# A change to a kernel

A Trainium2 kernel in Tile. Each change is traced through the code before it is run; then its result is given, and at the end why.

## The inputs

From the reference program:

~~~python
D_MODEL = 1024
BATCH = 1
SEQ = 1024
DEPTH = 2
CTX_LEN = 256
GRID_W = 64
EPS = 1e-6
N_MOD = 6
HEAD_DIM = 64
ATTN_WIDTH = D_MODEL // 2
N_HEADS = ATTN_WIDTH // HEAD_DIM
N_KV_HEADS = 2
Q_PER_KV = N_HEADS // N_KV_HEADS
ROPE_THETA = 10000.0
ATTN_BLOCK = 128
SSD_WIDTH = D_MODEL - ATTN_WIDTH
SSD_HEAD_DIM = 64
SSD_HEADS = SSD_WIDTH // SSD_HEAD_DIM
SSD_GROUPS = 2
HEADS_PER_GROUP = SSD_HEADS // SSD_GROUPS
D_STATE = 128
CONV_WIDTH = 5
SSD_CHUNK = 128
D_FF = -(-8 * D_MODEL // (3 * 256)) * 256
Q_DIM = N_HEADS * HEAD_DIM
KV_DIM = N_KV_HEADS * HEAD_DIM
BC_DIM = SSD_GROUPS * D_STATE
XBC_DIM = SSD_WIDTH + 2 * BC_DIM
IN_DIM = Q_DIM + 2 * KV_DIM + SSD_WIDTH + XBC_DIM + SSD_HEADS
IN_SPLITS = (Q_DIM, Q_DIM + KV_DIM, Q_DIM + 2 * KV_DIM, Q_DIM + 2 * KV_DIM + SSD_WIDTH,
             Q_DIM + 2 * KV_DIM + SSD_WIDTH + XBC_DIM)
kernel_name = 'hybrid_attn_ssd_dit_trunk'
_drawn_inputs = setup_inputs
def setup_inputs(seed: int = 0) -> dict:
    key = jax.random.key(seed)
    ks = jax.random.split(key, 24)
    f32 = jnp.float32
    L = DEPTH
    def nrm(k, shape, scale):
        return jax.random.normal(k, shape, f32) * scale
    def gain(k, shape):
        return 1.0 + 0.05 * jax.random.normal(k, shape, f32)
    dt0 = jnp.exp(jax.random.uniform(ks[14], (L, 2, SSD_HEADS), f32, math.log(1e-3), math.log(1e-1)))
    dt_bias = dt0 + jnp.log(-jnp.expm1(-dt0))
    a_log = jnp.log(jax.random.uniform(ks[15], (L, 2, SSD_HEADS), f32, 1.0, 16.0))
    nk = jax.random.split(ks[6], 4)
    return {
        'x': nrm(ks[0], (BATCH, SEQ, D_MODEL), 1.0),
        'c': nrm(ks[1], (BATCH, D_MODEL), 1.0),
        'ctx': nrm(ks[2], (BATCH, CTX_LEN, D_MODEL), 1.0),
        'c_ctx': nrm(ks[3], (D_MODEL,), 1.0),
        'w_mod': nrm(ks[4], (L, D_MODEL, N_MOD * D_MODEL), 0.5 * D_MODEL ** -0.5),
        'b_mod': nrm(ks[5], (L, N_MOD * D_MODEL), 0.02),
        'norm_mix_pre': gain(nk[0], (L, D_MODEL)),
        'norm_mix_post': gain(nk[1], (L, D_MODEL)),
        'norm_ffn_pre': gain(nk[2], (L, D_MODEL)),
        'norm_ffn_post': gain(nk[3], (L, D_MODEL)),
        'w_in': nrm(ks[10], (L, D_MODEL, IN_DIM), D_MODEL ** -0.5),
        'q_norm': gain(ks[11], (L, HEAD_DIM)),
        'k_norm': gain(ks[12], (L, HEAD_DIM)),
        'conv_w': nrm(ks[13], (L, CONV_WIDTH, XBC_DIM), CONV_WIDTH ** -0.5),
        'conv_b': nrm(ks[16], (L, XBC_DIM), 0.02),
        'dt_bias_fwd': dt_bias[:, 0],
        'dt_bias_bwd': dt_bias[:, 1],
        'a_log_fwd': a_log[:, 0],
        'a_log_bwd': a_log[:, 1],
        'd_skip': 1.0 + 0.1 * jax.random.normal(ks[17], (L, SSD_HEADS), f32),
        'ssd_norm': gain(ks[18], (L, SSD_WIDTH)),
        'w_out': nrm(ks[19], (L, D_MODEL, D_MODEL), D_MODEL ** -0.5),
        'w_gate': nrm(ks[20], (L, D_MODEL, D_FF), D_MODEL ** -0.5),
        'w_up': nrm(ks[21], (L, D_MODEL, D_FF), D_MODEL ** -0.5),
        'w_down': nrm(ks[22], (L, D_FF, D_MODEL), D_FF ** -0.5),
    }
def setup_inputs(seed=0):
    import zlib
    import numpy as np
    out = dict(_drawn_inputs(seed))
    spreads = {}
    factors = {'ctx': 5.034,
     'norm_ffn_post': 2.768,
     'q_norm': 8.0,
     'k_norm': 8.0,
     'conv_b': 5.386,
     'd_skip': 3.893,
     'ssd_norm': 2.801}
    for name, (base, spread) in spreads.items():
        noise = np.random.default_rng([zlib.crc32(name.encode()), seed]).standard_normal(out[name].shape)
        drawn = base * np.exp(spread * noise) if base else spread * noise
        out[name] = jnp.asarray(drawn.astype(out[name].dtype))
    for name, factor in factors.items():
        out[name] = (out[name] * factor).astype(out[name].dtype)
    return out
~~~

## The kernel

This version passes the check below. Parts that the changes do not touch are left out, as marked.

~~~python
# ... lines 1 to 3 stand in the diff
import concourse.bacc as bacc
import concourse.tile as tile
from concourse import mybir
F32 = mybir.dt.float32
F32R = mybir.dt.float32r
AF = mybir.ActivationFunctionType
ALU = mybir.AluOpType
AX = mybir.AxisListType
PSUM = bass.MemoryType.PSUM
DRAM = bass.MemoryType.DRAM
P = 128
D = 1024
KT = D // P
CTX = 256
LAT = 1024
TOK = CTX + LAT
NT = TOK // P
NCT = CTX // P
DEPTH = 2
NH = 8
HD = 64
DFF = 2816
NFF = DFF // P
EPS = 1e-6
ROWW = CTX + LAT + 6
XW = ROWW
# ... lines 30 to 39 stand in the diff
    tok = np.arange(LAT)
    row = (tok // 64).astype(np.float32)
    col = (tok % 64).astype(np.float32)
    ang = np.concatenate([row[:, None] * freqs, col[:, None] * freqs], axis=1).astype(np.float64)
    c, s = np.cos(ang).astype(np.float32), np.sin(ang).astype(np.float32)
    rope = np.concatenate([c, c, -s, s], axis=1)
    return np.ascontiguousarray(cst), np.ascontiguousarray(rope)
class Trunk:
    def __init__(self, nc, tc, es, I, out):
        self.nc, self.tc, self.es, self.I, self.out = nc, tc, es, I, out
        pool = lambda name, **kw: es.enter_context(tc.tile_pool(name=name, reuse_waits="tile", **kw))
        self.cst = pool("cst", bufs=1)
        self.raw = pool("raw", bufs=2)
        self.wr = pool("wr", bufs=5)
        self.big = pool("big", bufs=1)
        self.xp = pool("xp", bufs=5)
        self.s2p = pool("s2", bufs=7)
        self.sm = pool("sm", bufs=8)
# ... lines 58 to 68 stand in the diff
        self.junk = self.cst.tile([P, 512], F32, name="junk")
        self.mhalf = self.cst.tile([P, 16], F32, name="mhalf")
        nc.gpsimd.memset(self.mhalf, -0.5)
        d = lambda name, shape: self.dr.tile(shape, F32, name=name)
        self.mod_d = [d(f"mod{l}", [2, 6 * D]) for l in range(DEPTH)]
        self.x_d = [d(f"xs{i}", [TOK, D]) for i in range(2 * DEPTH)]
# ... lines 75 to 81 stand in the diff
        self.cols = {}
    def psw(self):
        return self.psm.tile([P, 512], F32, tag="w", bufs=5, name="ps_w")
    def pss(self):
        return self.psm.tile([P, 512], F32, tag="s", bufs=3, name="ps_s")
    def x(self, dt=F32, n=D):
        t = self.xp.tile([P, XW], F32, tag="x", name="xt")
        return t[:, :n] if dt is F32 else t[:, :n].bitcast(dt)
    def s2(self, dt=F32, n=512):
        t = self.s2p.tile([P, 512], F32, tag="s2", name="s2t")
        return t[:, :n] if dt is F32 else t[:, :n].bitcast(dt)
    def split(self, hi, lo, src, eng=None):
        self.nc.scalar.copy(hi, src)
        (eng or self.nc.vector).tensor_tensor(lo, src, hi.bitcast(F32), op=ALU.subtract)
    RING = 5
    def unit(self, parts, shape, dst=None):
        nc = self.nc
        n = int(np.prod(shape))
        r = self.raw.tile([P, 1024], F32, tag="raw", name="raw_t")
        rv = r[:, :n].rearrange("p (a b) -> p a b", a=shape[0])
        for sl, ap in parts:
            nc.sync.dma_start(rv[:, :, sl], ap)
        w = dst if dst is not None else self.wr.tile([P, 2, 1024], F32R, tag="w", name="w_t")
        self.split(w[:, 0, :n], w[:, 1, :n], r[:, :n], nc.gpsimd)
        return w[:, :, :n].rearrange("p s (a b) -> p s a b", a=shape[0])
    def plan(self):
        I = self.I
        seq = []
        kp = lambda w, a, b: w[:, a:b].rearrange("(k p) n -> p k n", p=P)
        def chunk(l, name, c0, n, extra=None):
            w = I["w_in"][l]
            for i in range(KT // 2):
                rows = w[i * 2 * P:(i + 1) * 2 * P]
                parts = [(slice(0, n), kp(rows, c0, c0 + n))]
                m = n
                if extra:
                    parts.append((slice(n, n + extra[1]), kp(rows, extra[0], extra[0] + extra[1])))
                    m = n + extra[1]
                seq.append(((l, name, i), parts, (2, m)))
        for l in range(DEPTH):
            for ct in range(8):
                c0 = 1280 + ct * P
# ... lines 124 to 140 left out
    def pump(self):
        while self.nemit < len(self.seq):
# ... lines 143 to 145 left out
            key, parts, shape = self.seq[i]
# ... lines 147 to 152 left out
    def mm3(self, out, st, mv, first, last):
        mm = self.nc.tensor.matmul
        mm(out, st[0], mv[0], start=first, stop=False)
        mm(out, st[0], mv[1], start=False, stop=False)
        mm(out, st[1], mv[0], start=False, stop=last)
    def rstd(self, ss, n, w=1):
        nc = self.nc
        r = self.sm.tile([P, 16], F32, tag="rstd", name="rstd_t")[:, :w]
        nc.gpsimd.tensor_scalar(r, ss, 1.0 / n, EPS, op0=ALU.mult, op1=ALU.add)
        nc.gpsimd.tensor_tensor(r, r, self.mhalf[:, :w], op=ALU.pow)
        return r
    def row_rstd(self, parts, n):
        nc = self.nc
        ss = self.sm.tile([P, 4], F32, tag="ss", name="ss_t")
        for i, a in enumerate(parts):
            nc.scalar.activation(self.junk[:, :a.shape[-1]], a, AF.Square, accum_out=ss[:, i:i + 1])
        if len(parts) == 2:
            nc.gpsimd.tensor_tensor(ss[:, 2:3], ss[:, 0:1], ss[:, 1:2], op=ALU.add)
            return self.rstd(ss[:, 2:3], n)
        return self.rstd(ss[:, 0:1], n)
    def silu_c(self):
        nc = self.nc
        ps = self.psw
        c16 = self.cst.tile([16, P], F32, name="c16")
        nc.sync.dma_start(c16[0:8], self.I["c"].rearrange("o (k p) -> (o k) p", p=P))
        nc.sync.dma_start(c16[8:16], self.I["c_ctx"].rearrange("(k p) -> k p", p=P))
        nc.scalar.activation(c16, c16, AF.Silu)
        t = ps()
        nc.tensor.transpose(t[:, 0:16], c16, self.ident[:16, :16])
# ... lines 182 to 233 stand in the diff
        s0 = 3 * which
        rows = self.s2(n=P)
        for i in range(2):
            for v in range(2):
                src = self.mod_d[l][v, (s0 + i) * D:(s0 + i + 1) * D].rearrange("(k p) -> k p", p=P)
                nc.sync.dma_start(rows[16 * i + 8 * v:16 * i + 8 * v + 8], src)
        w = self.I["norm_ffn_pre" if which else "norm_mix_pre"]
        nc.sync.dma_start(rows[32:40], w[l].rearrange("(k p) -> k p", p=P))
        t = ps()
        nc.tensor.transpose(t[:, 0:40], rows[0:40], self.ident[:40, :40])
        cc = self.cst.tile([P, 40], F32, name=f"cols{l}{which}")
        nc.vector.tensor_copy(cc, t[:, 0:40])
        for v in range(2):
            s = cc[:, 16 + 8 * v:24 + 8 * v]
            nc.vector.scalar_tensor_tensor(s, s, 1.0, cc[:, 32:40], op0=ALU.add, op1=ALU.mult)
        self.cols[l, which] = cc
    def prenorm(self, xs, dst, col0, l, which, v):
        nc = self.nc
        ps = self.psw
        cc = self.cols[l, which]
        n = len(xs) * P
        for a in xs:
            r = self.row_rstd([a[:, 0:512], a[:, 512:1024]], D)
            nc.gpsimd.tensor_scalar(a, a, r, 1.0, op0=ALU.mult, op1=ALU.mult)
        for k2 in range(0, KT, 2):
            t = ps()
            h = self.s2()
            for k in range(2):
                kt = k2 + k
                for j, a in enumerate(xs):
                    nc.tensor.transpose(t[:, k * n + j * P:k * n + (j + 1) * P], a[:, kt * P:(kt + 1) * P], self.ident)
            for k in range(2):
                kt = k2 + k
# ... lines 267 to 276 left out
    def hT_alloc(self, which):
        n = CTX if which == "hc" else 512
        return self.big.tile([P, KT, 2, n], F32R, tag=which, name=which)
# ... lines 280 to 286 left out
    def w_tok(self, l, name, m, tiles, proc, filler=None):
        for t in tiles:
            h, o = self.hslice(t)
            p = self.pss()
            for kt in range(KT):
                u = self.U[l, name, kt // 2]
                self.mm3(p[:, :m], (h[:, kt, 0, o:o + P], h[:, kt, 1, o:o + P]), (u[:, 0, kt % 2], u[:, 1, kt % 2]),
                         kt == 0, kt == KT - 1)
                if t == tiles[-1] and kt % 2:
                    self.free(l, name, kt // 2)
            proc(t, p)
            if filler:
                filler()
    def xbc(self, l, filler=None):
        nc, tc = self.nc, self.tc
        ps = self.psw
# ... lines 303 to 324 left out
        def conv(ct, row, ctx):
            o0 = 0 if ctx else 258
            n = ROWW - 4 - o0
            acc = self.x(n=n)
# ... lines 329 to 349 left out
        with tc.tile_pool(name=f"conv{l}", bufs=4, reuse_waits="tile") as self.convp:
# ... lines 351 to 367 left out
    def qk(self, l, t, p, nh, wname):
        nc = self.nc
        n = nh * HD
        pv = p.rearrange("p (h d) -> p h d", d=HD)
        sq = self.junk[:, :n]
        nc.scalar.activation(sq, p, AF.Square)
        ss = self.sm.tile([P, 8], F32, tag="ss8", name="ss8")[:, :nh]
        nc.vector.tensor_reduce(ss, sq.rearrange("p (h d) -> p h d", d=HD), axis=AX.X, op=ALU.add)
        r = self.rstd(ss, HD, nh)
        qn = self.s2(n=n)
        qv = qn.rearrange("p (h d) -> p h d", d=HD)
        nc.vector.tensor_tensor(qv, pv, r.unsqueeze(2).broadcast_to([P, nh, HD]), op=ALU.mult)
        w = self.qkw[l, wname]
        a = self.s2(n=n)
        av = a.rearrange("p (h d) -> p h d", d=HD)
        if t < NCT:
            nc.vector.tensor_tensor(av, qv, w[:, 0:HD].unsqueeze(1).broadcast_to([P, nh, HD]), op=ALU.mult)
            return av
        rt = self.sm.tile([P, 2 * HD], F32, tag="rope", bufs=2, name="rope_t")
        nc.sync.dma_start(rt, self.I["rope"][(t - NCT) * P:(t - NCT + 1) * P, :])
        nc.gpsimd.tensor_tensor(rt, rt, w, op=ALU.mult)
        nc.vector.tensor_tensor(av, qv, rt[:, 0:HD].unsqueeze(1).broadcast_to([P, nh, HD]), op=ALU.mult)
        b = self.s2(n=n)
        bv = b.rearrange("p (h s d) -> p h s d", s=2, d=32)
        sw = qn.rearrange("p (h s d) -> p h s d", s=2, d=32)
        tb = rt[:, HD:].rearrange("p (s d) -> p s d", d=32)
        for s in range(2):
            nc.vector.tensor_tensor(bv[:, :, s], sw[:, :, 1 - s], tb[:, s].unsqueeze(1).broadcast_to([P, nh, 32]), op=ALU.mult)
        nc.vector.tensor_tensor(a, a, b, op=ALU.add)
        return av
    def kv_proc(self, l, t, p):
# ... lines 399 to 413 stand in the diff
        st = self.x(F32R).rearrange("p (h c d) -> p h c d", c=2, d=HD)
        self.split(st[:, :, 0], st[:, :, 1], q)
        o = self.x(F32R)
        for g in range(2):
            pt = self.psw()
            for h in range(4):
# ... lines 420 to 429 stand in the diff
        for nm in ("q_norm", "k_norm"):
            w = self.cst.tile([P, 2 * HD], F32, tag=nm, name=f"{nm}{l}")
            a = self.I[nm][l:l + 1, :]
            nc.sync.dma_start(w[:, 0:64], a.broadcast_to([P, 64]))
            nc.sync.dma_start(w[:, 64:96], a[:, 32:64].broadcast_to([P, 32]))
            nc.sync.dma_start(w[:, 96:128], a[:, 0:32].broadcast_to([P, 32]))
            self.qkw[l, nm] = w
    def ssd_prep(self, l, kv):
        nc = self.nc
        ps = self.psw
        n = NT * 8
        bias = self.sm.tile([P, 16], F32, tag="dtb", bufs=2, name="dtbias")
        A = self.sm.tile([P, 16], F32, tag="dtA", bufs=2, name="dtA")
        self.dsk = kv.tile([P, 8], F32, name="dsk")
        nc.sync.dma_start(self.dsk, self.I["d_skip"][l:l + 1, :].broadcast_to([P, 8]))
        for d, nm in enumerate(("fwd", "bwd")):
            nc.sync.dma_start(bias[:, 8 * d:8 * d + 8], self.I["dt_bias_" + nm][l:l + 1, :].broadcast_to([P, 8]))
            nc.sync.dma_start(A[:, 8 * d:8 * d + 8], self.I["a_log_" + nm][l:l + 1, :].broadcast_to([P, 8]))
        nc.scalar.activation(A, A, AF.Exp)
        u, v, w = self.s2(n=2 * n), self.s2(n=2 * n), self.s2(n=2 * n)
        dt = self.dt = kv.tile([P, 2, NT, 8], F32, name="dt")
        dtf = dt[:].rearrange("p d t h -> p (d t h)")
        bb = lambda a, d: a[:, 8 * d:8 * d + 8].unsqueeze(1).broadcast_to([P, NT, 8])
        v4 = lambda a: a.rearrange("p (d t h) -> p d t h", d=2, h=8)
        for d in range(2):
            nc.vector.tensor_tensor(dt[:, d], self.dt_raw[:], bb(bias, d), op=ALU.add)
        nc.vector.scalar_tensor_tensor(u, dtf, -1.0, dtf, op0=ALU.mult, op1=ALU.max)
        nc.scalar.activation(u, u, AF.Exp, scale=-1.0)
        nc.vector.tensor_scalar(v, u, 2.0, None, op0=ALU.add)
        nc.vector.reciprocal(v, v)
        nc.vector.tensor_tensor(u, u, v, op=ALU.mult)
        nc.vector.tensor_tensor(v, u, u, op=ALU.mult)
        nc.vector.tensor_scalar(w, v, 1.0 / 17.0, 1.0 / 15.0, op0=ALU.mult, op1=ALU.add)
        for m in (13.0, 11.0, 9.0, 7.0, 5.0, 3.0, 1.0):
            nc.vector.tensor_tensor(w, w, v, op=ALU.mult)
            nc.vector.tensor_scalar(w, w, 1.0 / m, None, op0=ALU.add)
        nc.vector.scalar_tensor_tensor(w, u, 2.0, w, op0=ALU.mult, op1=ALU.mult)
        nc.vector.scalar_tensor_tensor(dtf, dtf, 0.0, w, op0=ALU.max, op1=ALU.add)
        for d in range(2):
            nc.vector.scalar_tensor_tensor(v4(u)[:, d], dt[:, d], -1.0, bb(A, d), op0=ALU.mult, op1=ALU.mult)
        ex = self.ex = kv.tile([P, 3, 2, NT, 8], F32, name="ex")
        exf = ex[:].rearrange("p a d t h -> p (a d t h)")
        p = ps()
        for i, m in enumerate((self.m_le, self.m_ge, self.m_gt, self.m_lt, self.ones, self.ones)):
            nc.tensor.matmul(p[:, i * n:(i + 1) * n], m, u[:, (i % 2) * n:(i % 2 + 1) * n], start=True, stop=True)
        nc.scalar.activation(exf, p[:, 0:6 * n], AF.Exp)
        nc.vector.tensor_tensor(ex[:, 1], ex[:, 1], dt[:], op=ALU.mult)
        nc.scalar.activation(v, u, AF.Exp)
        p = ps()
        for d in range(2):
            nc.tensor.transpose(p[:n, d * P:(d + 1) * P], v[:, d * n:(d + 1) * n], self.ident)
        e = self.s2(n=2 * P)
        nc.vector.tensor_copy(e[:n], p[:n, 0:2 * P])
        nc.vector.memset(e[:n, 0:1], 0.0)
# ... lines 484 to 489 stand in the diff
        hb8 = lambda a: a.unsqueeze(2).broadcast_to([P, 8, HD])
        v8 = lambda a: a.rearrange("p (h d) -> p h d", d=HD)
        need = lambda c: l == 0 or c >= NCT
        H = [None, None]
        zero = self.s2()
        nc.gpsimd.memset(zero, 0.0)
        for d in range(2):
            c0 = self.ORDER[d][0]
            if need(c0):
                nc.scalar.dma_start(self.h_d[l][c0, :, d], zero)
        for k in range(NT - 1):
            for d in range(2):
# ... lines 502 to 504 left out
                nc.vector.tensor_tensor(v8(xb[:, 0:512]), v8(xb[:, 0:512]), hb8(self.ex[:, 1, d, c]), op=ALU.mult)
                p = self.psw()
# ... lines 507 to 509 left out
                nxt = self.s2()
                if H[d] is None:
                    nc.scalar.copy(nxt, p)
                else:
                    nc.gpsimd.tensor_tensor(v8(nxt), v8(H[d]), hb8(self.ex[:, 2, d, c]), op=ALU.mult)
                    nc.vector.tensor_tensor(nxt, nxt, p, op=ALU.add)
                H[d] = nxt
# ... lines 517 to 554 stand in the diff
            for d in range(2):
                for g in range(2):
                    nc.tensor.matmul(pi[d][:, g * 256:(g + 1) * 256], bc[:, 2 + g], hin[:, d, g * 256:(g + 1) * 256], start=True, stop=True)
# ... lines 558 to 574 stand in the diff
            for k in range(4):
                nc.tensor.transpose(pt[:, k * P:(k + 1) * P], y[:, k * P:(k + 1) * P], self.ident)
            m = self.x(F32R).rearrange("p (k s n) -> p k s n", k=4, s=2)
# ... lines 578 to 588 stand in the diff
        w = self.x()
        nc.sync.dma_start(g, self.mod_d[l][v:v + 1, sec * D:(sec + 1) * D].broadcast_to([P, D]))
        nc.sync.dma_start(w, self.I[wname][l:l + 1, :].broadcast_to([P, D]))
        nc.gpsimd.tensor_tensor(g, g, w, op=ALU.mult)
        return g
    def postnorm(self, halves, acc, t, grow, src, dst, pool_add=False):
        nc = self.nc
        r = self.row_rstd(halves, D)
        xt = self.x()
        nc.sync.dma_start(xt, self.x_src(src, t))
        for i in range(2):
            s = slice(i * 512, (i + 1) * 512)
            nc.vector.scalar_tensor_tensor(acc[:, s], halves[i], r, grow[:, s], op0=ALU.mult, op1=ALU.mult)
# ... lines 602 to 614 stand in the diff
        wo = [self.U[l, "o", kt] for kt in range(self.RING)]
        for kt in range(self.RING, KT):
            i = kt - self.RING
            dst = hb[:, i * 2048:(i + 1) * 2048].rearrange("p (s n) -> p s n", s=2)
            wo.append(self.unit([(slice(0, 1024), w[kt * P:(kt + 1) * P, :].unsqueeze(1))], (1, 1024), dst))
        tiles = list(range(0 if l == 0 else NCT, NT))
        units = [(t, g, hp) for t in tiles for g in range(2) for hp in range(2)]
        qs, prs, lat = {}, {}, {}
        def load_q(t):
            qs[t] = []
            for c in range(2):
# ... lines 626 to 629 left out
                qs[t].append(q)
        def scores(u):
            t, g, hp = u
            nk = (NCT if t < NCT else NT) * P
            if t not in qs:
                load_q(t)
            pr = []
            for h in range(2):
                hd = 4 * g + 2 * hp + h
                pb = pbuf[count["p"] % 6][:, :nk]
                count["p"] += 1
                st = self.sm.tile([P, 8], F32, tag="att", bufs=12, name="att_st")
                n = 0
                for j in range(0, nk, 512):
# ... lines 644 to 650 stand in the diff
                if n > 1:
                    nmx = st[:, 3:4]
                    nc.vector.tensor_reduce(nmx, st[:, 0:n], axis=AX.X, op=ALU.min)
                nc.scalar.activation(pb, pb, AF.Exp, bias=nmx, scale=-1.0, accum_out=st[:, 4:5])
                nc.vector.reciprocal(st[:, 5:6], st[:, 4:5])
                nc.gpsimd.tensor_scalar(pb, pb, st[:, 5:6], 1.0, op0=ALU.mult, op1=ALU.mult)
                pr.append(pb)
            prs[u] = pr
        def values(u):
            t, g, hp = u
            nk = NCT if t < NCT else NT
            pr = prs.pop(u)
            av = self.psw()[:, 0:256]
            for k2 in range(0, nk, 2):
                tp = self.psw()
# ... lines 666 to 678 stand in the diff
            o = self.s2(n=P)
            for r in range(2):
                nc.vector.tensor_tensor(o[64 * r:64 * r + 64], av[0:64, r * P:(r + 1) * P], lo[0:64, r * P:(r + 1) * P], op=ALU.add)
            ma = mxa[t % 2]
            self.split(ma[:, 2 * g + hp, 0], ma[:, 2 * g + hp, 1], o)
        grow = {}
        def oproj(t):
# ... lines 686 to 688 left out
            ms = self.x(F32R).rearrange("p (k s n) -> p k s n", k=4, s=2)
            nc.gpsimd.dma_start(ms, self.mix_d[l][t].rearrange("p (k s n) -> p k s n", k=4, s=2))
            halves = []
            for n in range(2):
                p = self.psw()
                for kt in range(KT):
                    m = mxa[t % 2][:, kt] if kt < 4 else ms[:, kt - 4]
                    u = wo[kt][:, :, 0, n * 512:(n + 1) * 512]
                    self.mm3(p, (m[:, 0], m[:, 1]), (u[:, 0], u[:, 1]), kt == 0, kt == KT - 1)
                halves.append(p)
            self.postnorm(halves, self.x(), t, grow[v], 2 * l - 1, self.x_d[2 * l][t * P:(t + 1) * P, :])
        scores(units[0])
        for i, u in enumerate(units):
# ... lines 702 to 707 stand in the diff
        for kt in range(self.RING):
            self.free(l, "o", kt)
    def pre_pair(self, span, i, src, l, which):
        nm, t0, n = span
        if i == 0:
            self.hT[nm] = self.hT_alloc(nm)
        t = t0 // P + 2 * i
# ... lines 715 to 717 left out
        self.prenorm(xs, self.hT[nm], t * P - t0, l, which, 1 if nm == "hc" else 0)
# ... lines 719 to 721 left out
    def ffn(self, l, grp, spans, acc, filler=None, done=None):
# ... lines 723 to 725 left out
        def gateup(ff):
            ps = {}
            for kind in "gu":
                u = self.U[l, kind, grp, ff]
                for nm, t0, n in spans:
                    h = self.hT[nm]
                    p = self.psw()
                    for kt in range(KT):
                        self.mm3(p[:, :n], (u[:, 0, kt], u[:, 1, kt]), (h[:, kt, 0, :], h[:, kt, 1, :]), kt == 0, kt == KT - 1)
                    ps[kind, nm] = p
                self.free(l, kind, grp, ff)
            for nm, t0, n in spans:
# ... lines 738 to 740 left out
                hd = self.x(F32R, n=2 * n).rearrange("p (s n) -> p s n", s=2)
# ... lines 742 to 765 left out
        for ff in range(1, NFF):
# ... lines 767 to 769 left out
            if filler:
                filler(ff)
        down([LAST, LAST + 1])
    def finish(self, l, t, acc, pool_add=False):
        v = 1 if t < NCT else 0
        if self.fgrow[0] != (l, v):
            self.fgrow = ((l, v), self.gate_row(l, 5, "norm_ffn_post", v))
        a = acc[t]
        dst = self.x_d[1][t * P:(t + 1) * P, :] if l == 0 else self.out[0, (t - NCT) * P:(t - NCT + 1) * P, :]
        return self.postnorm([a[:, 0:512], a[:, 512:1024]], a, t, self.fgrow[1], 2 * l, dst, pool_add)
    def finish_pair(self, span, i, acc):
# ... lines 781 to 784 left out
        xs = [self.finish(0, t + j, acc) for j in range(2)]
        self.prenorm(xs, self.hT[nm], t * P - t0, 1, 0, 1 if nm == "hc" else 0)
def emit(nc, tc, I, out, dump=None):
    with ExitStack() as es:
        k = Trunk(nc, tc, es, I, out)
        k.hT, k.fgrow = {}, (None, None)
        k.plan()
        SC, SA, SB = k.SPANS
        tiles = list(range(NT))
        step = lambda g: lambda *a: next(g, None)
        k.silu_c()
        k.mod_first()
        k.mod_cols(0, 0)
# ... lines 798 to 824 stand in the diff
                A = lambda t, tag, n: accp.tile([P, D], F32, tag=tag, bufs=n, name="ffn_acc")
                if l == 0:
# ... lines 827 to 842 stand in the diff
                            k.finish_pair(span, i, acc)
                        if ff == 0:
                            accb.update({t: A(t, "acc", 6) for t in range(6, 10)})
                    k.ffn(0, 1, (SB,), accb, fill_b)
                    for i in range(2):
                        k.finish_pair(SB, i, accb)
                else:
                    hc = k.big.tile([P, 4096], F32, tag="hc", name="acc_c")
                    acc = {t: hc[:, (t - 2) * D:(t - 1) * D] if t < 6 else A(t, "acc", 4) for t in range(NCT, NT)}
                    k.pre_span(SA, 2, 1, 1)
                    k.pre_span(SB, 2, 1, 1)
                    k.ffn(1, 0, (SA, SB), acc, None, lambda t: k.finish(1, t, acc, t % 2 == 1))
NAMES = ["x", "c", "ctx", "c_ctx", "w_mod", "b_mod", "norm_mix_pre", "norm_mix_post", "norm_ffn_pre", "norm_ffn_post",
         "w_in", "q_norm", "k_norm", "conv_w", "conv_b", "dt_bias_fwd", "dt_bias_bwd", "a_log_fwd", "a_log_bwd", "d_skip",
         "ssd_norm", "w_out", "w_gate", "w_up", "w_down"]
def kernel(**inputs):
    from concourse.bass_utils import run_bass_kernel_spmd
    nc = bacc.Bacc("TRN2", target_bir_lowering=False, num_devices=1)
    cst, rope = consts()
    arrays, I = {}, {}
    for name in NAMES:
        arrays["in_" + name] = np.ascontiguousarray(inputs[name])
    arrays["in_cst"], arrays["in_rope"] = cst, rope
    for name, a in arrays.items():
        I[name[3:]] = nc.dram_tensor(name, a.shape, mybir.dt.from_np(a.dtype), kind="ExternalInput").ap()
    out = nc.dram_tensor("out_x", (1, LAT, D), F32, kind="ExternalOutput").ap()
    with tile.TileContext(nc, schedule_with_timeline_sim=True) as tc:
        emit(nc, tc, I, out)
    r = run_bass_kernel_spmd(nc, [arrays], core_ids=[0])
    return r.results[0]["out_x"]
~~~

## The check

Each version is built for the chip and then run in the instruction-level simulator with its race detector on. The run must end, and the outputs must be finite and agree with the reference within bounds. A version can fail by a data race, a semaphore race, a deadlock, NaN or inf, wrong values, a read of memory that it has not written, or a refusal by the build. The simulator fills memory that was never written with NaN and refuses most reads of bytes that still belong to an earlier tile. Tile gives a tile its slot at its first write; tiles of one tag take their slots in the order in which the code first writes them, while other ready work may be reordered; a deadlock over slots is found when the kernel is built.

## Change 1, to the kernel above

~~~diff
--- before.py
+++ after.py
@@ -1,3 +1,4 @@
+import itertools
 from contextlib import ExitStack
 import numpy as np
 import concourse.bass as bass
@@ -30,10 +31,10 @@
 def consts():
     i = np.arange(P)
     j, k = i[:, None], i[None, :]
-    sel = np.zeros((P, 32), np.float32)
-    for v in range(2):
-        sel[v::32, v] = 1.0
-    parts = [j == k, j <= k, j > k, j >= k, j < k, np.ones((P, P), bool), sel]
+    pick = np.zeros((P, 2 * NT), np.float32)
+    for n in range(2 * NT):
+        pick[n, n] = pick[32 + n, n] = 1.0
+    parts = [j == k, j <= k, j > k, j >= k, j < k, np.ones((P, P), bool), pick]
     cst = np.concatenate([np.asarray(p, np.float32) for p in parts], axis=1)
     n = np.arange(16, dtype=np.float32)
     freqs = (np.float32(10000.0) ** (-n / np.float32(16))).astype(np.float32)
@@ -58,11 +59,12 @@
         self.psm = es.enter_context(tc.tile_pool(name="psm", bufs=1, space=PSUM, reuse_waits="tile"))
         self.grp = pool("grow", bufs=1)
         self.dr = es.enter_context(tc.tile_pool(name="dr", bufs=1, space=DRAM))
-        c = self.cst.tile([P, 6 * P + 32], F32, name="cst_all")
+        c = self.cst.tile([P, 6 * P + 2 * NT], F32, name="cst_all")
         nc.sync.dma_start(c, I["cst"])
         self.ident = c[:, 0:P]
         self.m_le, self.m_gt, self.m_ge, self.m_lt, self.ones = (c[:, k * P:(k + 1) * P] for k in range(1, 6))
-        self.sel = c[:, 6 * P:6 * P + 32]
+        self.pick = self.cst.tile([64, 2 * NT], F32R, name="pick")
+        nc.vector.tensor_copy(self.pick, c[0:64, 6 * P:6 * P + 2 * NT])
         ir = self.cst.tile([P, P], F32R, name="ident_r")
         nc.vector.tensor_copy(ir, self.ident)
         self.ident_r = ir
@@ -75,7 +77,8 @@
         self.xtok_d = [d(f"xtok{l}", [TOK, 768]) for l in range(DEPTH)]
         self.bc_d = [d(f"bc{l}", [4, P, TOK]) for l in range(DEPTH)]
         self.q_d = [d(f"q{l}", [NT, P, 1024]) for l in range(DEPTH)]
-        self.z_d = [d(f"z{l}", [TOK, 512]) for l in range(DEPTH)]
+        self.k_d = [d(f"k{l}", [P, 2, TOK]) for l in range(DEPTH)]
+        self.v_d = [d(f"v{l}", [NT, P, 256]) for l in range(DEPTH)]
         self.ea_d = [d(f"ea{l}", [2, NT, 8, P]) for l in range(DEPTH)]
         self.h_d = [d(f"hs{l}", [NT, P, 2, 512]) for l in range(DEPTH)]
         self.mix_d = [d(f"mix{l}", [NT, P, 1024]) for l in range(DEPTH)]
@@ -182,52 +185,43 @@
         self.cT = self.cst.tile([P, KT, 32], F32, name="cT")
         nc.vector.memset(self.cT, 0.0)
         nc.vector.tensor_copy(self.cT[:, :, 0:2], t[:, 0:16].rearrange("p (v k) -> p k v", v=2))
-    def mod_half(self, l, sec, h, tiles):
-        nc = self.nc
-        c0 = sec * D + h * 512
-        acc = self.psw()
-        for i in range(KT // 2):
-            r = tiles(i)
-            q, kh = i // 2, i % 2
+    def mod_section(self, l, sec, tiles, ps):
+        nc = self.nc
+        acc = ps()
+        for kt in range(KT):
+            r = tiles(kt)
             for j in range(4):
-                nc.tensor.matmul(acc[32 * j:32 * j + 32, q * 256:(q + 1) * 256], self.cT[:, 4 * kh + j, :], r[:, j], start=kh == 0,
-                                 stop=kh == 1, tile_position=(0, 32 * j))
-            if i < KT // 2 - 1:
+                nc.tensor.matmul(acc[32 * j:32 * j + 32, 0:256], self.cT[:, kt, :], r[:, j * 256:(j + 1) * 256], start=kt == 0,
+                                 stop=kt == KT - 1, tile_position=(0, 32 * j))
+            if kt < KT - 1:
                 yield
-        bm = self.s2()
-        nc.vector.memset(bm[0:32], 0.0)
-        nc.sync.dma_start(bm[0:2], self.I["b_mod"][l:l + 1, c0:c0 + 512].broadcast_to([2, 512]))
-        mp = self.s2()
-        nc.scalar.copy(mp, acc)
-        t = self.psw()
-        nc.tensor.matmul(t[0:32], self.sel, mp, start=True, stop=True, tile_position=(0, 0))
-        nc.vector.tensor_tensor(bm[0:32], bm[0:32], t[0:32], op=ALU.add)
-        nc.scalar.dma_start(self.mod_d[l][:, c0:c0 + 512], bm[0:2])
+        bm = self.s2(n=256)
+        nc.gpsimd.memset(bm, 0.0)
+        for j in range(4):
+            c0 = sec * D + j * 256
+            nc.sync.dma_start(bm[32 * j:32 * j + 2], self.I["b_mod"][l:l + 1, c0:c0 + 256].broadcast_to([2, 256]))
+        nc.vector.tensor_tensor(bm, bm, acc[:, 0:256], op=ALU.add)
+        for j in range(4):
+            nc.sync.dma_start(self.mod_d[l][:, sec * D + j * 256:sec * D + (j + 1) * 256], bm[32 * j:32 * j + 2])
         yield
-    def mod_src(self, l, sec, h, i):
-        c0 = sec * D + h * 512 + (i // 2) * 256
-        r0 = (i % 2) * 4 * P
-        return self.I["w_mod"][l, r0:r0 + 4 * P, c0:c0 + 256].rearrange("(k p) n -> p k n", p=P)
-    def mod_stream(self, l, secs):
+    def mod_src(self, l, sec, kt):
+        return self.I["w_mod"][l, kt * P:(kt + 1) * P, sec * D:(sec + 1) * D]
+    def mod_stream(self, l, secs, ps):
         for sec in secs:
-            for h in range(2):
-                def tiles(i):
-                    r = self.raw.tile([P, 1024], F32, tag="raw", name="raw_m")[:].rearrange("p (k n) -> p k n", k=4)
-                    self.nc.sync.dma_start(r, self.mod_src(l, sec, h, i))
-                    return r
-                yield from self.mod_half(l, sec, h, tiles)
+            def tiles(kt):
+                r = self.raw.tile([P, 1024], F32, tag="raw", name="raw_m")
+                self.nc.sync.dma_start(r, self.mod_src(l, sec, kt))
+                return r
+            yield from self.mod_section(l, sec, tiles, ps)
     def mod_first(self):
         st = {}
         for sec, tag in ((0, "hb"), (1, "ha")):
-            st[sec] = self.big.tile([P, 8192], F32, tag=tag, name="mod_st")
-            for h in range(2):
-                for i in range(4):
-                    o = (4 * h + i) * 1024
-                    self.nc.sync.dma_start(st[sec][:, o:o + 1024].rearrange("p (k n) -> p k n", k=4), self.mod_src(0, sec, h, i))
+            st[sec] = self.big.tile([P, KT, 1024], F32, tag=tag, name="mod_st")
+            for kt in range(KT):
+                self.nc.sync.dma_start(st[sec][:, kt], self.mod_src(0, sec, kt))
         for sec in range(2):
-            for h in range(2):
-                for _ in self.mod_half(0, sec, h, lambda i: st[sec][:, (4 * h + i) * 1024:(4 * h + i + 1) * 1024].rearrange("p (k n) -> p k n", k=4)):
-                    pass
+            for _ in self.mod_section(0, sec, lambda kt: st[sec][:, kt], self.psw):
+                pass
     def mod_cols(self, l, which):
         nc = self.nc
         ps = self.psw
@@ -399,15 +393,19 @@
         nc = self.nc
         nc.vector.tensor_copy(self.dt_raw[:, t, :], p[:, 256:264])
         pv = p[:, 128:256].rearrange("p (g d) -> p g d", d=HD)
-        vh = self.vst[:, t, :, 0:HD]
-        self.split(vh, self.vst[:, t, :, HD:], pv)
+        vs = self.s2(F32R, 256)
+        vv = vs.rearrange("p (g c d) -> p g c d", g=2, c=2)
+        self.split(vv[:, :, 0], vv[:, :, 1], pv)
+        nc.scalar.dma_start(self.v_d[l][t], vs.bitcast(F32))
         k = self.qk(l, t, p[:, 0:128], 2, "k_norm")
         ks = self.s2(F32R, 256).rearrange("p (g c d) -> p g c d", g=2, c=2)
         self.split(ks[:, :, 0], ks[:, :, 1], k)
         pt = self.psw()
         for g in range(2):
             nc.tensor.transpose(pt[:, g * P:(g + 1) * P].bitcast(F32R), ks[:, g].rearrange("p c d -> p (c d)"), self.ident_r)
-        nc.scalar.copy(self.kst[:, :, t * P:(t + 1) * P], pt[:, 0:256].rearrange("p (g n) -> p g n", g=2))
+        ko = self.s2(n=256)
+        nc.scalar.copy(ko, pt[:, 0:256])
+        nc.scalar.dma_start(self.k_d[l][:, :, t * P:(t + 1) * P], ko.rearrange("p (g n) -> p g n", g=2))
     def q_proc(self, l, t, p):
         nc = self.nc
         q = self.qk(l, t, p, NH, "q_norm")
@@ -420,10 +418,6 @@
                 nc.tensor.transpose(pt[:, h * P:(h + 1) * P].bitcast(F32R), st[:, 4 * g + h].rearrange("p c d -> p (c d)"), self.ident_r)
             nc.scalar.copy(o[:, g * 512:(g + 1) * 512], pt)
         nc.scalar.dma_start(self.q_d[l][t], o.bitcast(F32))
-    def z_proc(self, l, t, p):
-        z = self.s2()
-        self.nc.scalar.activation(z, p, AF.Silu)
-        self.nc.scalar.dma_start(self.z_d[l][t * P:(t + 1) * P, :], z)
     def load_qkw(self, l):
         nc = self.nc
         self.qkw = getattr(self, "qkw", {})
@@ -484,6 +478,12 @@
         nc.vector.memset(e[:n, 2 * P - 1:2 * P], 0.0)
         for d in range(2):
             nc.scalar.dma_start(self.ea_d[l][d].rearrange("t h p -> (t h) p"), e[:n, d * P:(d + 1) * P])
+        er = self.x()
+        nc.sync.dma_start(er[0:2 * NT], self.ea_d[l].rearrange("d t h p -> (d t) (h p)"))
+        self.eaT = kv.tile([64, 1024], F32R, name="eaT")
+        nc.vector.tensor_scalar(self.eaT, er[0:64], 0.0, None, op0=ALU.mult)
+        nc.scalar.copy(self.eaT[0:2 * NT], er[0:2 * NT])
+        nc.vector.tensor_tensor(self.eaT[32:32 + 2 * NT], er[0:2 * NT], self.eaT[0:2 * NT].bitcast(F32), op=ALU.subtract)
     ORDER = (tuple(range(NT)), (1, 0) + tuple(range(NT - 1, 1, -1)))
     def ssd_states(self, l):
         nc = self.nc
@@ -517,38 +517,35 @@
                 if need(cn):
                     nc.scalar.dma_start(self.h_d[l][cn, :, d], nxt)
             yield
-    def ssd(self, l):
-        nc = self.nc
-        hc = self.big.tile([P, 4096], F32, tag="hc", name="ssd_c")
-        ha = self.big.tile([P, 8192], F32, tag="ha", name="ssd_a")
-        bufs = [hc[:, i * 1024:(i + 1) * 1024] for i in range(4)]
-        bufs += [ha[:, i * 1024:(i + 1) * 1024] for i in range(8)]
+    def ssd(self, l, lp):
+        nc = self.nc
         hb8 = lambda a: a.unsqueeze(2).broadcast_to([P, 8, HD])
         v8 = lambda a: a.rearrange("p (h d) -> p h d", d=HD)
         nrm = self.grp.tile([P, D], F32, tag="grow", name="ssd_nrm")[:, 0:512]
         nc.sync.dma_start(nrm, self.I["ssd_norm"][l:l + 1, :].broadcast_to([P, 512]))
         def decays(c):
-            i0 = 4 * (c % 3)
-            ea, L = bufs[i0:i0 + 2], bufs[i0 + 2:i0 + 4]
+            L = [lp.tile([P, 1024], F32, tag="L", bufs=4, name="ssd_L") for d in range(2)]
             for d in range(2):
-                nc.sync.dma_start(ea[d], self.ea_d[l][d:d + 1, c].rearrange("o h p -> o (h p)").broadcast_to([P, 1024]))
                 nc.gpsimd.affine_select(L[d].rearrange("p (h n) -> p h n", h=8), self.dt[:, d, c].unsqueeze(2).broadcast_to([P, 8, P]),
                                         pattern=[[0, 8], [1, P]], compare_op=ALU.is_equal, fill=0.0, base=0, channel_multiplier=-1)
-            nc.vector.tensor_tensor_scan(L[0], ea[0], L[0], 0.0, op0=ALU.mult, op1=ALU.add)
-            nc.vector.tensor_tensor_scan(L[1][:, ::-1], ea[1][:, ::-1], L[1][:, ::-1], 0.0, op0=ALU.mult, op1=ALU.add)
+                i = d * NT + c
+                for h in range(2):
+                    ea = self.pss()
+                    nc.tensor.matmul(ea, self.pick[:, i:i + 1].broadcast_to([64, P]), self.eaT[:, h * 512:(h + 1) * 512], start=True, stop=True)
+                    Lh = L[d][:, h * 512:(h + 1) * 512]
+                    if d:
+                        Lh, ea = Lh[:, ::-1], ea[:, ::-1]
+                    nc.vector.tensor_tensor_scan(Lh, ea, Lh, 0.0, op0=ALU.mult, op1=ALU.add)
             nc.gpsimd.tensor_tensor(L[0], L[0], L[1], op=ALU.add)
             return L[0]
         def chunk(c, W):
-            bx = self.x()
+            bx, hin = self.x(), self.x().rearrange("p (d n) -> p d n", d=2)
             bc = bx[:, 0:512].rearrange("p (a n) -> p a n", a=4)
             xt = bx[:, 512:1024]
             nc.sync.dma_start(bc, self.bc_d[l][:, :, c * P:(c + 1) * P].rearrange("a p n -> p a n"))
             nc.sync.dma_start(xt, self.xtok_d[l][c * P:(c + 1) * P, 0:512])
-            hin = self.x().rearrange("p (d n) -> p d n", d=2)
             nc.sync.dma_start(hin, self.h_d[l][c])
-            z = self.s2()
-            nc.sync.dma_start(z, self.z_d[l][c * P:(c + 1) * P, :])
-            pg = self.pss()
+            pg = self.psw()
             for g in range(2):
                 nc.tensor.matmul(pg[:, g * P:(g + 1) * P], bc[:, g], bc[:, 2 + g], start=True, stop=True)
             pi = [self.psw(), self.psw()]
@@ -558,17 +555,20 @@
             v4 = lambda a: a.rearrange("p (g h n) -> p g h n", g=2, h=4)
             nc.vector.tensor_tensor(v4(W), v4(W), pg[:, 0:256].rearrange("p (g n) -> p g n", g=2).unsqueeze(2).broadcast_to([P, 2, 4, P]),
                                     op=ALU.mult)
-            py = self.pss()
+            py = self.psw()
             for h in range(8):
                 nc.tensor.matmul(py[:, h * HD:(h + 1) * HD], W[:, h * P:(h + 1) * P], xt[:, h * HD:(h + 1) * HD], start=True, stop=True)
             y, y2 = self.s2(), self.s2()
             nc.vector.tensor_tensor(v8(y), v8(pi[0]), hb8(self.ex[:, 0, 0, c]), op=ALU.mult)
             nc.vector.tensor_tensor(v8(y2), v8(pi[1]), hb8(self.ex[:, 0, 1, c]), op=ALU.mult)
+            return py, y, y2, xt
+        def finish(c, py, y, y2, xt):
             nc.gpsimd.tensor_tensor(y2, y2, y, op=ALU.add)
-            nc.gpsimd.tensor_tensor(v8(y), v8(xt), hb8(self.dsk[:]), op=ALU.mult)
+            for h in range(8):
+                nc.scalar.activation(y[:, h * HD:(h + 1) * HD], xt[:, h * HD:(h + 1) * HD], AF.Copy, scale=self.dsk[:, h:h + 1])
             nc.gpsimd.tensor_tensor(y, y, y2, op=ALU.add)
             nc.vector.tensor_tensor(y, y, py, op=ALU.add)
-            nc.vector.tensor_tensor(y, y, z, op=ALU.mult)
+            nc.vector.tensor_tensor(y, y, zs.pop(c), op=ALU.mult)
             r = self.row_rstd([y], 512)
             nc.vector.scalar_tensor_tensor(y, y, r, nrm, op0=ALU.mult, op1=ALU.mult)
             pt = self.psw()
@@ -578,11 +578,21 @@
             self.split(m[:, :, 0], m[:, :, 1], pt.rearrange("p (k n) -> p k n", k=4))
             nc.scalar.dma_start(self.mix_d[l][c].rearrange("p (k s n) -> p k s n", k=4, s=2), m.bitcast(F32))
         cs = list(range(0 if l == 0 else NCT, NT))
+        zs, mid = {}, {}
+        def gate(t, p):
+            zs[t] = self.s2()
+            nc.scalar.activation(zs[t], p, AF.Silu)
         Ws = {cs[0]: decays(cs[0])}
-        for i, c in enumerate(cs):
-            if i + 1 < len(cs):
-                Ws[cs[i + 1]] = decays(cs[i + 1])
-            chunk(c, Ws.pop(c))
+        def steps():
+            for i in range(len(cs) + 1):
+                if i + 1 < len(cs):
+                    Ws[cs[i + 1]] = decays(cs[i + 1])
+                if i < len(cs):
+                    mid[i] = chunk(cs[i], Ws.pop(cs[i]))
+                if i:
+                    finish(cs[i - 1], *mid.pop(i - 1))
+                yield
+        return gate, steps()
     def gate_row(self, l, sec, wname, v):
         nc = self.nc
         g = self.grp.tile([P, D], F32, tag="grow", name="gate_row")
@@ -602,13 +612,18 @@
         (nc.gpsimd if pool_add else nc.vector).tensor_tensor(xt, xt, acc, op=ALU.add)
         nc.scalar.dma_start(dst, xt)
         return xt
-    def attention(self, l):
+    def attention(self, l, atp, filler=None):
         nc = self.nc
         ha = self.big.tile([P, 8192], F32, tag="ha", name="att_a")
         hb = self.big.tile([P, 8192], F32R, tag="hb", name="att_b")
         hc = self.big.tile([P, 4096], F32R, tag="hc", name="att_c")
         pbuf = [ha[:, i * TOK:(i + 1) * TOK] for i in range(6)]
-        ptb = [hc[:, i * 1024:(i + 1) * 1024].rearrange("p (s n) -> p s n", s=2) for i in range(4)]
+        kst = hc[:, 0:2 * TOK].rearrange("p (g n) -> p g n", g=2)
+        vst = atp.tile([P, NT, 2, P], F32R, name="vst")
+        nc.gpsimd.dma_start(kst, self.k_d[l])
+        nc.gpsimd.dma_start(vst.rearrange("p t g n -> p t (g n)"), self.v_d[l].rearrange("t p n -> p t n"))
+        ptb = [hc[:, 3072:4096]] + [atp.tile([P, 1024], F32R, name=f"att_pt{i}") for i in range(2)]
+        ptb = [a.rearrange("p (s n) -> p s n", s=2) for a in ptb]
         mxa = [hb[:, 6144 + i * 1024:7168 + i * 1024].rearrange("p (k s n) -> p k s n", k=4, s=2) for i in range(2)]
         count = {"p": 0, "t": 0}
         w = self.I["w_out"][l]
@@ -644,7 +659,7 @@
                     m = min(512, nk - j)
                     s = self.pss()
                     for c in range(2):
-                        nc.tensor.matmul(s[:, :m], qs[t][c][:, hd], self.kst[:, g, j:j + m], start=c == 0, stop=c == 1)
+                        nc.tensor.matmul(s[:, :m], qs[t][c][:, hd], kst[:, g, j:j + m], start=c == 0, stop=c == 1)
                     nc.vector.tensor_scalar(pb[:, j:j + m], s[:, :m], -0.125, None, op0=ALU.mult, op1=ALU.min, accum_out=st[:, n:n + 1])
                     n += 1
                 nmx = st[:, 0:1]
@@ -666,13 +681,13 @@
                 for k in range(2):
                     for h in range(2):
                         nc.tensor.transpose(tp[:, (2 * k + h) * P:(2 * k + h + 1) * P], pr[h][:, (k2 + k) * P:(k2 + k + 1) * P], self.ident)
-                pt = ptb[count["t"] % 4]
+                pt = ptb[count["t"] % 3]
                 count["t"] += 1
                 self.split(pt[:, 0], pt[:, 1], tp)
                 for k in range(2):
                     for c in range(2):
                         kt = k2 + k
-                        nc.tensor.matmul(av, self.vst[:, kt, g], pt[:, c, k * 256:(k + 1) * 256], start=kt == 0 and c == 0,
+                        nc.tensor.matmul(av, vst[:, kt, g], pt[:, c, k * 256:(k + 1) * 256], start=kt == 0 and c == 0,
                                          stop=kt == nk - 1 and c == 1)
             lo = self.s2(n=256)
             nc.scalar.copy(lo[0:64], av[64:128])
@@ -702,6 +717,8 @@
             if i + 1 < len(units):
                 scores(units[i + 1])
             values(u)
+            if filler:
+                filler()
             if i % 4 == 3 and i > 3:
                 oproj(tiles[i // 4 - 1])
         oproj(tiles[-1])
@@ -798,27 +815,34 @@
         k.pump()
         for span in k.SPANS:
             k.pre_span(span, -1, 0, 0)
+        def drain(*gs):
+            for g in gs:
+                for _ in g:
+                    pass
         for l in range(DEPTH):
-            ms = k.mod_stream(0, (2, 3, 4, 5)) if l == 0 else iter(())
+            ms = k.mod_stream(0, (2, 3, 4), k.psw) if l == 0 else iter(())
             k.load_qkw(l)
             k.xbc(l, step(ms))
             with tc.tile_pool(name=f"kv{l}", bufs=1, reuse_waits="tile") as kv:
-                k.kst = kv.tile([P, 2, TOK], F32R, name="kst")
-                k.vst = kv.tile([P, NT, 2, P], F32R, name="vst")
                 k.dt_raw = kv.tile([P, NT, 8], F32, name="dt_raw")
                 qt = tiles if l == 0 else tiles[NCT:]
                 k.w_tok(l, "kv", 264, tiles, lambda t, p: k.kv_proc(l, t, p), step(ms))
                 k.ssd_prep(l, kv)
                 st = k.ssd_states(l)
-                both = lambda: (next(ms, None), next(st, None))
-                k.w_tok(l, "q", 512, qt, lambda t, p: k.q_proc(l, t, p), both)
-                k.w_tok(l, "z", 512, qt, lambda t, p: k.z_proc(l, t, p), both)
-                for g in (ms, st):
-                    for _ in g:
-                        pass
+                k.w_tok(l, "q", 512, qt, lambda t, p: k.q_proc(l, t, p), lambda: (next(ms, None), next(st, None)))
+                drain(ms, st)
+                gate, ss = k.ssd(l, kv)
+                k.w_tok(l, "z", 512, qt, gate, step(ss))
+                drain(ss)
                 k.mod_cols(l, 1)
-                k.ssd(l)
-                k.attention(l)
+            with tc.tile_pool(name=f"att{l}", bufs=1, reuse_waits="tile") as atp:
+                if l == 0:
+                    m1 = itertools.chain(k.mod_stream(0, (5,), k.pss), k.mod_stream(1, range(6), k.pss))
+                    k.attention(l, atp, lambda: (next(m1, None), next(m1, None)))
+                    drain(m1)
+                    k.mod_cols(1, 0)
+                else:
+                    k.attention(l, atp)
             if dump and dump(k, l):
                 return
             with tc.tile_pool(name=f"acc{l}", bufs=1, reuse_waits="tile") as accp:
@@ -827,16 +851,10 @@
                     acc = {t: A(t, "acc", 6) for t in range(6)}
                     k.pre_span(SC, 0, 0, 1)
                     k.pre_span(SA, 0, 0, 1)
-                    m1 = k.mod_stream(1, range(6))
                     def fill_a(ff):
                         if ff in (3, 6):
                             k.pre_pair(SB, ff // 3 - 1, 0, 0, 1)
-                        for _ in range(2 if ff < 18 else 4):
-                            next(m1, None)
                     k.ffn(0, 0, (SC, SA), acc, fill_a)
-                    for _ in m1:
-                        pass
-                    k.mod_cols(1, 0)
                     accb = {}
                     def fill_b(ff):
                         for span, i in {0: ((SC, 0), (SA, 0)), 1: ((SA, 1),)}.get(ff, ()):
~~~

### Trace

1. The hunks in order.
- Import of `itertools`.
- `consts`: `sel` [128,32] becomes `pick` [128,20], ones at (n,n) and (32+n,n).
- `cst_all` is 788 wide; new F32R tile `pick` [64,20].
- DRAM: `z_d` goes; `k_d` [128,2,1280] and `v_d` [10,128,256] come.
- `mod_section`: one PSUM tile over 8 kt, four column tiles, bias through `bm` (tag s2).
- `kv_proc`: K and V go to DRAM through two more s2 tiles.
- `z_proc` removed.
- `ssd_prep`: `er` (tag x) and `eaT` [64,1024] F32R.
- `ssd`: tag `L` with 4 slots, decay rows from a matmul into tag s, `chunk`/`finish` split, `gate` holds z in s2.
- `attention`: `kst` in `hc`, `vst` and two `att_pt` in `atp`, ring of 3, a filler.
- `emit`: SSD steps inside the z projection; modulation sections 5 and layer 1 inside attention on tag s.

2. `mod_section`. Matmul j writes `acc[32*j:32*j+32, 0:256]`, so each group owns one quadrant. The Trainium skill, page "PSUM — Partial Sum Buffer", states that groups in different quadrants of one bank are independent, so `start=kt == 0` on each j clears only its own bits. All 128 partitions are written, and `memset(bm, 0.0)` covers `bm`, so `tensor_tensor(bm, bm, acc[:, 0:256])` reads written bytes. Rows 32j+v go to columns `sec*D + j*256`, matching `r[:, j*256:(j+1)*256]`. Section 5 of layer 0 is first read in `finish`, after `drain(m1)`. Section 2 is drained before attention by `drain(ms, st)`.

3. The new block in `ssd_prep`, by partition, with NT = 10.
- `er = self.x()` is a fresh tile of tag x, viewed [128,1024].
- Its only write is `dma_start(er[0:2 * NT], ...)`: partitions 0 to 19, from `ea_d` as (d t) = 20 rows of (h p) = 1024.
- The next line but one is `tensor_scalar(self.eaT, er[0:64], 0.0, None, op0=ALU.mult)`, which reads partitions 0 to 63.

Does anything write `er[20:64]` under this name first? No: the allocation, the DMA and the read stand together in the diff, with only the `eaT` allocation between. placeholder The simulator refuses such a read. Multiplying by 0.0 does not remove the read. This happens in layer 0 on every schedule.

4. Is the rest of that block legal for the build? `scalar.copy(self.eaT[0:20], er[0:20])` writes the high part. The subtract reads `er[0:20]` and `eaT[0:20]`, both starting at partition 0, so the two SBUF inputs share a quadrant; the output starts at 32. `pick[n,n] = pick[32+n,n] = 1` then adds high and low rows. Had rows 20 to 31 and 52 to 63 been true zeros, the values would be right.

5. `decays`. For i = d*10 + c, in 0 to 19, the stationary `pick[:, i:i+1].broadcast_to([64, P])` has a column step of 0, and the output is [128,512], one bank. The Trainium skill does not say whether a zero-step F32R stationary is accepted; this stays an open build risk. The scan has one PSUM input, `ea`, and one SBUF input. Halves hold four heads each, and the scan restarts from 0.0 at a head boundary, where the `memset` lines zero `e` at column 0 (forward) and 255 (backward). Tag L: step i writes two tiles for chunk i+1 while `L[0]` of chunk i is live and its `L[1]` is done after the add: three live of four.

6. Tag w (5 slots) in steps. Step 0: `pg`, `pi[0]`, `pi[1]`, `py0`; the first three free inside `chunk`. Step 1: `py0` held, `pg`, `pi`, `pi`, `py1` make five. Then `pt` of `finish(0)` needs a slot, and `pg1` frees after the W multiply, which does not depend on `finish`. Every later step repeats this count, and the last step runs `finish` alone.

7. Tag s2 (7 slots). At `chunk(1)`: `zs0`, `y0`, `y2_0`, `zs1`, `y1`, `y2_1` are six. `gate(2)` follows `finish(0)`, which frees three. `gate` for tile i runs in `proc` before filler step i, and `finish(cs[i-1])` pops a z written one trip earlier. With 10 tiles the fillers run steps 0 to 9, and `drain(ss)` runs step 10. Tag x (5): `bx0` held, `bx1`, `hin1`, `m` make four. Tag s (3): `p` frees at the Silu and each `ea` at its scan. No wait points at later code.

8. K and V round trip. `v_d[l][t]` takes layout (g c d), and `vst[:, kt, g]` is the 128 columns high then low, as before. `k_d` columns `t*128` are written for all ten tiles in both layers. The reloads go F32 to F32R, a cast, and are issued on `nc.gpsimd`; the Trainium skill, page "DMA: Bandwidth & Descriptors", ties casts to that queue. The DRAM tiles come from a Tile pool, so the reload depends on the stores. `kst` takes `hc[:, 0:2560]` and `ptb[0]` takes 3072 to 4096, disjoint. `hc` and `ha` are next reallocated in attention, after the z projection has read `hT`.

9. Modulation inside attention. `acc` holds one s slot over eight yields while `scores` turns the other two; each `s` frees at its `tensor_scalar`. A section yields 8 times, so 7 sections need 56; 40 units give 80 calls. `bm` is short-lived in s2. The three extra `wo` units use `raw` before any filler runs.

10. Space per partition. The kv pool loses `kst` and `vst` (10240 B each) and gains L (16384 B) and `eaT` (4096 B): 20480 against 20480. The att pool is 10240 + 8192 = 18432 B, opened after kv closes. Constants grow by 80 B less 48 B. The full total cannot be formed from the printed lines, and growth is negligible. The weight ring order is in lines left out; the order kv, q, z, o is unchanged.

11. Weighing. The slot counts in steps 5 to 9 close, and no certain build refusal is found; the broadcast stationary of step 5 is only a possible one. The read `er[0:64]` in step 3 is certain, and it comes in layer 0 before any SSD step or attention. The forecast is a refused read of partitions 20 to 63 of `er`, which still hold another tile's bytes.

Verdict before the run: it reads memory that it has not written, or goes out of bounds (chance of passing: 6 in 100).

### Result

The version read memory that it had not written, or went out of bounds.

~~~text
RuntimeError: Attempt to read data for sbuf tensor xt_2272 (id: 264) accessed memory that's potentially conflicting with
  - xt_1355 (line 91, 
~~~

## Trying a fix

Step 3 found this fault: `xt_2272` is likely `er`, whose partitions 20 to 63 still hold bytes of earlier x tiles such as `xt_1355`. The message is cut after line 91. Zeroing `er[0:64]` before the 20-row load supplies every byte the zeroing multiply reads.

~~~diff
--- before.py
+++ after.py
@@ -480,4 +480,5 @@
             nc.scalar.dma_start(self.ea_d[l][d].rearrange("t h p -> (t h) p"), e[:n, d * P:(d + 1) * P])
         er = self.x()
+        nc.gpsimd.memset(er[0:64], 0.0)
         nc.sync.dma_start(er[0:2 * NT], self.ea_d[l].rearrange("d t h p -> (d t) (h p)"))
         self.eaT = kv.tile([64, 1024], F32R, name="eaT")
~~~

All 64 partitions read by `tensor_scalar` are now written, and the load into rows 0 to 19 overlaps the memset, so it is ordered after it. Rows 20 to 31 and 52 to 63 of `eaT` become true zeros. No tile or slot is added, and the earlier version already passed the build. What remains is whatever the stop hid in the decay matmul, the SSD steps, the K and V reloads or the attention filler; those traced clean. Chance of passing: 80 in 100.

The patched version passed the check.

The added line touches `er` alone, so the pass bears out that `xt_2272` is `er` and that the refused read was the only fault the check found; the patched version was not run on a chip. The patch cures the fault and gives up only a little freedom in order, since the load of `er` now waits for the memset. The forecast's "those traced clean" goes too far for the decay matmul, whose broadcast stationary step 5 left as an open build risk.

## Why change 1 failed

The deciding rule is the check's: the simulator refuses most reads of bytes that still belong to an earlier tile, and a slot passes to a new tile without its partitions being cleared. Before the change no such block existed: the decay rows came from `ea_d` by a broadcast DMA that wrote all 128 partitions before the scan read them.

On a chip (not run), finite leftovers times 0.0 give zero and `pick` is zero on those rows, so harm needs a NaN or inf in the slot.

The trace in hindsight. Step 3 decided it, and its description of the partition ranges holds. Step 10's count of the constants stands: `cst_all` shrinks from 800 to 788 columns (48 B) and `pick` adds 80 B. One count in step 9 is off by one: `acc` holds its slot over seven yields, not eight, because `tensor_tensor(bm, bm, acc[:, 0:256], op=ALU.add)` reads it for the last time before the section's eighth yield; this does not touch the verdict. The patched version keeps the zero-step stationary of step 5, so the build accepts it. Its pass also shows that the slots of steps 5 to 9 bring no deadlock. Step 3's list of earlier slot holders and step 10's ring order rested partly on left-out lines.

To carry over. When a tile is filled on only some partitions or columns, compare the range of each later read with the range written under that name. A `tensor_scalar` multiply by 0.0 used to clear a destination still reads its source.
